# A change to a kernel

A Trainium2 kernel in Tile for eight cores. Each change is traced through the code before it is run; then its result is given, and at the end why.

## The inputs

From the reference program:

~~~python
D_MODEL = 1024
BATCH = 1
SEQ = 1024
DEPTH = 1
HEAD_DIM = 64
D_MIX = D_MODEL
GM_GROUPS = 4
GM_WIDTH = GM_GROUPS * HEAD_DIM
GM_CHUNK = 128
NSA_HEADS = 8
NSA_KV_HEADS = 2
NSA_WIDTH = NSA_HEADS * HEAD_DIM
NSA_KV_WIDTH = NSA_KV_HEADS * HEAD_DIM
CMP_BLOCK = 32
CMP_STRIDE = 16
CMP_HIDDEN = 2 * HEAD_DIM
SLC_BLOCK = 64
N_SLC = 16
WINDOW = 512
Q_BLOCK = 128
N_BRANCH = 3
HG_HEADS = 4
HG_WIDTH = HG_HEADS * HEAD_DIM
HG_CHUNK = 64
N_GROUPS = 4
EXPERTS_PER_GROUP = 4
N_EXPERTS = N_GROUPS * EXPERTS_PER_GROUP
TOP_K = 2
D_EXPERT = 512
IN_SPLITS = (GM_WIDTH, GM_WIDTH, NSA_WIDTH) + (NSA_KV_WIDTH,) * 6 + (N_BRANCH * NSA_HEADS,) + (HG_WIDTH,) * 4
IN_COLS = 2 * GM_WIDTH + NSA_WIDTH + 6 * NSA_KV_WIDTH + N_BRANCH * NSA_HEADS + 4 * HG_WIDTH
DEEPNORM_ALPHA = (2.0 * DEPTH) ** 0.25
DEEPNORM_BETA = (8.0 * DEPTH) ** -0.25
LN_EPS = 1e-5
RMS_EPS = 1e-6
NEG_INF = -1e30
FORCE_SELECT = 1e4
kernel_name = 'hybrid_gmlp_nsa_hgrn2_hmoe_deepnorm'
~~~

The reference program's inputs, by name, type and shape, before any split over the cores:

~~~text
x: bfloat16 [1, 1024, 1024]
w_in: bfloat16 [1, 1024, 2840]
gm_v_gain: bfloat16 [1, 256]
gm_v_bias: bfloat16 [1, 256]
gm_w_s: bfloat16 [1, 4, 128, 128]
gm_b_s: bfloat16 [1, 4, 128]
cmp_pos: bfloat16 [1, 2, 32, 64]
cmp_w1: bfloat16 [1, 2, 2048, 128]
cmp_w2: bfloat16 [1, 2, 128, 64]
nsa_gate_b: bfloat16 [1, 24]
hg_lower: bfloat16 [1, 256]
out_gain: bfloat16 [1, 1024]
w_out: bfloat16 [1, 1024, 1024]
ln1_g: bfloat16 [1, 1024]
ln1_b: bfloat16 [1, 1024]
router_group_w: bfloat16 [1, 1024, 4]
router_group_b: bfloat16 [1, 4]
router_expert_w: bfloat16 [1, 1024, 16]
router_expert_b: bfloat16 [1, 16]
exp_w_gate: bfloat16 [1, 16, 1024, 512]
exp_w_up: bfloat16 [1, 16, 1024, 512]
exp_w_down: bfloat16 [1, 16, 512, 1024]
ln2_g: bfloat16 [1, 1024]
ln2_b: bfloat16 [1, 1024]
~~~

## The kernel

This version passes the check below. Parts that the changes do not touch are left out, as marked.

~~~python
import numpy as np
import ml_dtypes
from concourse import mybir, bass
from concourse.replica_groups import PhysicalAddress, get_dma_mask_from_physical, logical_to_physical_core_id
BF = mybir.dt.bfloat16
F32 = mybir.dt.float32
AF = mybir.ActivationFunctionType
OP = mybir.AluOpType
AX = mybir.AxisListType
G8 = [list(range(8))]
NEG = -1e30
ALPHA = 2.0 ** 0.25
LEVELS = (128, 64, 32, 16, 8, 4, 2)
C_ID, C_PT = 0, 128
C_FL, C_EO = 640, 656
C_CQ, C_CK, C_WQ, C_WK, C_TR, C_CMQ = [672 + 128 * i for i in range(6)]
C_HM = 1440
C_CMK = C_HM + 1024
C_IO = C_CMK + 1024
C_TS, C_ON, C_PR, C_R32, C_T11 = C_IO + 256, C_IO + 384, C_IO + 512, C_IO + 536, C_IO + 568
C_END = C_T11 + 11
Q0, K0, W0, X0, VS0, VW0, G0, SW = 0, 128, 256, 384, 512, 577, 642, 648
NT, NT0 = 11, 8
def _consts():
# ... lines 25 to 45 left out
    pr = np.ones((128, 8, 3), np.float32)
# ... lines 47 to 56 left out
    t[:, C_T11:C_T11 + 11] = 128 * np.arange(11)[None, :]
    return t.astype(ml_dtypes.bfloat16)
def input_shard_spec():
    return {}
def kernel(tc, ins, outs):
    nc = tc.nc
    out = outs[0]
    V, A, P, T, S = nc.vector, nc.scalar, nc.gpsimd, nc.tensor, nc.sync
# ... lines 65 to 69 left out
    from contextlib import ExitStack
    es = ExitStack()
    with es:
        const = es.enter_context(tc.sbuf_pool(name="const", bufs=1))
        es1 = ExitStack()
        ph1 = es1.enter_context(tc.sbuf_pool(name="ph1", bufs=1))
        wk = es1.enter_context(tc.sbuf_pool(name="wk", bufs=2))
        psw = es1.enter_context(tc.psum_pool(name="psw", bufs=5))
        pss = es1.enter_context(tc.psum_pool(name="pss", bufs=3))
        def bank():
            return psw.tile([128, 512], F32, name="bank", tag="bank")
        def big():
            return psb.tile([128, 1024], F32, name="big", tag="big")
        def small(shape=(128, 512), dt=F32):
            return pss.tile(list(shape), dt, name="small", tag="small")
        ct = const.tile([128, C_END], BF, name="ct")
        xown = const.tile([128, 1024], BF, name="xown")
        wbig = const.tile([128, 24576], BF, name="wbig")
        chunks = []
        o_ = 0
        for c0, c1 in ((512, 1024), (1024, 1408), (1408, 1816), (1816, 2328), (2328, 2840), (0, 512)):
            chunks.append((c0, c1, wbig[:, o_:o_ + 8 * (c1 - c0)].rearrange("p (k c) -> p k c", k=8)))
            o_ += 8 * (c1 - c0)
        def win(k, a, b):
            for c0, c1, v in chunks:
                if c0 <= a and b <= c1:
                    return v[:, k, a - c0:b - c0]
            raise ValueError((a, b))
        ident = ct[:, C_ID:C_ID + 128]
        def wload(c0, c1, eng=S):
            v = [v for a, b, v in chunks if (a, b) == (c0, c1)][0]
            eng.dma_start(out=v, in_=w_in[:, c0:c1].rearrange("(k p) c -> p k c", p=128))
        S.dma_start(out=xown[:], in_=ins["x"][0][bass.ds(pid * 128, 128), :])
        A.dma_start(out=ct[:, 0:C_CQ], in_=ctab[:, 0:C_CQ])
        wload(1816, 2328)
        wload(2328, 2840)
        A.dma_start(out=ct[:, C_CQ:C_CMK], in_=ctab[:, C_CQ:C_CMK])
# ... lines 107 to 109 left out
        pos = ph1.tile([32, 128], BF, name="pos")
        S.dma_start(out=pos[:].rearrange("l (w d) -> l w d", w=2), in_=ins["cmp_pos"][0].rearrange("w l d -> l w d"))
        w2 = ph1.tile([128, 2, 64], BF, name="w2")
        S.dma_start(out=w2[:], in_=ins["cmp_w2"][0].rearrange("w h d -> h w d"))
        gb = ph1.tile([128, 3], BF, name="gb")
        S.dma_start(out=gb[:], in_=ins["nsa_gate_b"][0:1, bass.ds(pid * 3, 3)].broadcast_to([128, 3]))
        w1 = ph1.tile([128, 32, 128], BF, name="w1")
        S.dma_start(out=w1[0:64], in_=ins["cmp_w1"][0][0].rearrange("(l d) h -> d l h", d=64))
        ws = ph1.tile([128, 4, 128], BF, name="ws")
        bs = ph1.tile([128, 4], BF, name="bs")
        gvg = ph1.tile([128, 256], BF, name="gvg")
        gvb = ph1.tile([128, 256], BF, name="gvb")
        gain = ph1.tile([128, 5], BF, name="gain")
# ... lines 123 to 129 left out
        xTo = ph1.tile([128, 1024], BF, name="xTo")
# ... lines 131 to 135 left out
        xhl = const.tile([128, 2, 1024], BF, name="xhl")
        V.tensor_scalar(xhl[:, 0, :], xown[:], ALPHA, None, OP.mult)
        V.scalar_tensor_tensor(xhl[:, 1, :], xown[:], ALPHA, xhl[:, 0, :], OP.mult, OP.subtract)
        snd = ph1.tile([128, 8, SW], BF, name="snd")
# ... lines 140 to 143 left out
        half = const.tile([128, 32], F32, name="half")
        P.memset(half[:], -0.5)
        kca = ph1.tile([128, 128], BF, name="kca")
        P.memset(kca[0:64, :], 0.0)
        P.tensor_copy(kca[64:128, :], ct[64:128, C_PT + 384:C_PT + 512])
        hh = ph1.tile([128, 2, 64], BF, name="hh")
        P.memset(hh[:], 0.0)
        vca = ph1.tile([128, 65], BF, name="vca")
        P.memset(vca[:], 0.0)
        P.memset(vca[:, 64:65], 1.0)
        rst = ph1.tile([128, 256], F32, name="rst")
        P.memset(rst[:], 1.0)
        P.memset(rst[:].rearrange("p (j t) -> p j t", j=2)[:, :, 0:1], 0.0)
        def rep(ap, n=4):
            return ap.unsqueeze(1).broadcast_to([ap.shape[0], n, ap.shape[1]])
        def a_proj1():
            ps = small()
            for j in range(4):
                for k in range(8):
                    T.matmul(ps[:, j * 128:(j + 1) * 128], lhsT=win(k, 512 + j * 128, 640 + j * 128), rhs=xt(k), start=(k == 0), stop=(k == 7))
            p3 = ps[:].rearrange("p (j t) -> p j t", j=4)
            A.activation(snd[0:64, 0::2, Q0:Q0 + 128], p3[0:64], AF.Copy, scale=0.125)
            V.tensor_scalar(snd[0:64, 1::2, Q0:Q0 + 128], p3[64:128], 0.125, None, OP.mult)
# ... lines 167 to 194 left out
        def norm_stats(src, n, eps):
            sq = wk.tile([128, 4, 64], F32, name="sq")
            P.tensor_tensor(sq[:, 0:n], src, src, OP.mult)
            ss = wk.tile([128, 8], F32, name="ss")
            V.tensor_reduce(ss[:, 0:n], sq[:, 0:n], AX.X, OP.add)
            V.tensor_scalar(ss[:, 0:n], ss[:, 0:n], 1.0 / 64, eps, OP.mult, OP.add)
            P.tensor_tensor(ss[:, 0:n], ss[:, 0:n], half[:, 0:n], OP.pow)
            return ss[:, 0:n]
        def bc(ap, n):
            return ap.unsqueeze(2).broadcast_to([128, n, 64])
        q2 = ph1.tile([128, 256], BF, name="q2")
        ff = ph1.tile([128, 256], F32, name="ff")
        hio = ph1.tile([128, 2, 4, 64], BF, name="hio")
        k2 = ph1.tile([128, 256], BF, name="k2")
        bn = ph1.tile([128, 256], F32, name="bn")
        ybl = ph1.tile([128, 2, 4, 64], BF, name="ybl")
        gx = ph1.tile([128, 2, 4, 64], BF, name="gx")
        vpid = nc.vector.partition_id()
        flag = ph1.tile([128, 1], F32, name="flag")
        V.tensor_copy(flag[:], ct[:, bass.ds(vpid % 2 + C_EO, 1)])
        cfl = ph1.tile([128, 8], F32, name="cfl")
        V.tensor_copy(cfl[:], ct[:, bass.ds(C_FL + 8 - vpid, 8)])
        def hg_proj():
            ps = small()
            for j in range(4):
                for k in range(8):
                    T.matmul(ps[:, j * 128:(j + 1) * 128], lhsT=win(k, 1816 + j * 128, 1944 + j * 128), rhs=xt(k), start=(k == 0), stop=(k == 7))
            A.copy(q2[:], ps[:, 0:256])
            V.tensor_copy(ff[:], ps[:, 256:512])
            ps = small()
            for k in range(8):
                T.matmul(ps[:], lhsT=xt(k), rhs=win(k, 2328, 2840), start=(k == 0), stop=(k == 7))
            A.copy(hio[:].rearrange("p a h d -> p (a h d)"), ps[:])
        gxf = ph1.tile([128, 512], F32, name="gxf")
        gxt = ph1.tile([128, 512], F32, name="gxt")
        def gm_a():
            ps = small()
            for k in range(8):
                T.matmul(ps[:], lhsT=xt(k), rhs=win(k, 0, 512), start=(k == 0), stop=(k == 7))
            A.copy(gxf[:], ps[:])
            P.tensor_tensor(gxt[:], gxf[:], gxf[:], OP.mult)
        def gm_b():
            V.tensor_scalar(gxt[:], gxt[:], 0.044715, 1.0, OP.mult, OP.add)
            P.tensor_tensor(gxt[:], gxt[:], gxf[:], OP.mult)
        def gm_c():
            A.activation(gxt[:], gxt[:], AF.Tanh, scale=0.7978845608028654)
            A.mul(gxf[:], gxf[:], 0.5)
        def gm_d():
            V.tensor_copy(gx[0:1, 0, 0, 0:1], kca[0:1, 0:1])
            V.scalar_tensor_tensor(gx[:].rearrange("p a h d -> p (a h d)"), gxt[:], 1.0, gxf[:], OP.add, OP.mult)
            V.tensor_reduce(mu[:], gx[:, 1], AX.X, OP.add)
            V.tensor_scalar(mu[:], mu[:], 1.0 / 64, None, OP.mult)
            P.tensor_tensor(gc[:], gx[:, 1], bc(mu[:], 4), OP.subtract)
        mu = ph1.tile([128, 4], F32, name="mu")
        gc = ph1.tile([128, 4, 64], F32, name="gc")
        gvn = ph1.tile([128, 4, 64], BF, name="gvn")
        yg = ph1.tile([128, 4, 64], F32, name="yg")
        def hg_decay():
            sp = wk.tile([128, 256], F32, name="sp", bufs=1)
            A.activation(sp[:], ff[:], AF.Softplus, scale=-1.0)
            V.tensor_tensor_scan(bn[:], rst[:], sp[:], 0.0, OP.mult, OP.add)
            P.tensor_tensor(sp[:], ff[:], sp[:], OP.add)
            A.activation(k2[:], sp[:], AF.Exp, scale=-1.0)
        wl = [ph1.tile([128, 256], BF, name=f"W{l}") for l in range(7)]
        def hg_level(l):
            B = LEVELS[l]
# ... lines 261 to 264 left out
            D3 = v3(wk.tile([128, 256], F32, name="hD")[:])
            P.tensor_tensor(D3[:, :, 0:h], b3[:, :, 0:h], ref, OP.subtract)
            V.tensor_tensor(D3[:, :, h:], ref, b3[:, :, h:], OP.subtract)
            E3 = v3(wk.tile([128, 256], BF, name="hE")[:])
# ... lines 269 to 272 left out
        Eq = ph1.tile([128, 256], BF, name="Eq")
        us = ph1.tile([128, 130], F32, name="us")
        b4 = bn[:].rearrange("p (j t) -> p j t", j=2)
        def hg_state_prep():
            Dk = wk.tile([128, 256], F32, name="hD")
            V.tensor_tensor(Dk[:].rearrange("p (j t) -> p j t", j=2), b4, b4[:, :, 127:128].broadcast_to([128, 2, 128]), OP.subtract)
            Ek = wk.tile([128, 256], BF, name="hE")
            A.activation(Ek[:], Dk[:], AF.Exp)
            kd = wk.tile([128, 256], BF, name="kd", bufs=1)
# ... lines 282 to 286 left out
            kdT = wk.tile([128, 256], BF, name="kdT", bufs=1)
# ... lines 288 to 296 left out
        yh = ph1.tile([128, 4, 64], F32, name="yh")
        def hg_chunk(h):
# ... lines 299 to 301 left out
            am = wk.tile([128, 1024], BF, name="am")
# ... lines 303 to 318 left out
        posT = ph1.tile([128, 32], BF, name="posT")
# ... lines 320 to 322 left out
        pbs = ph1.tile([128, 2], F32, name="pbs")
        def cmp_bias(w):
            r = slice(w * 64, (w + 1) * 64)
            pb = small()
            for l in range(32):
                T.matmul(pb[:, 0:1], lhsT=w1[r, l, :], rhs=posT[r, l:l + 1], start=(l == 0), stop=(l == 31))
            V.tensor_copy(pbs[:, w:w + 1], pb[:, 0:1])
        cmp_bias(0)
        rcva = ph1.tile([128, 8, SW], BF, name="rcva")
        uga = ph1.tile([128, 8, 130], F32, name="uga")
        with tc.collective(replica_groups=G8, shared_outs=[rcva[:], uga[:]], sems=2) as cc_:
            sem, sem2 = cc_.sems
            inc2 = cc_.remote_dma_broadcast_einops(uga[:], us[:], remote_sem=sem2, repeat="R p f -> S p R f")
            inc = cc_.remote_dma_broadcast_einops(rcva[:].bitcast(F32), snd[:].bitcast(F32), remote_sem=sem, rearrange="R p S f -> S p R f")
            cc_.wait_inc(sem, inc, acquire=[rcva[:]])
            cc_.wait_inc(sem2, inc2, acquire=[uga[:]])
        def gate(dst, src):
            P.tensor_copy(dst, src)
        r0 = rcva[0:1, 0, X0:X0 + 1]
        gate(w1[64:65, 0, 0:1], pbs[64:65, 0:1])
        S.dma_start(out=w1[64:128], in_=ins["cmp_w1"][0][1].rearrange("(l d) h -> d l h", d=64))
        gate(ct[0:1, C_CMK:C_CMK + 1], pbs[0:1, 0:1])
        S.dma_start(out=ct[:, C_CMK:], in_=ctab[:, C_CMK:])
# ... lines 346 to 350 left out
        S.dma_start(out=ws[:], in_=ins["gm_w_s"][0].rearrange("g t s -> t g s"))
        S.dma_start(out=gvg[:], in_=ins["gm_v_gain"][0:1, :].broadcast_to([128, 256]))
        S.dma_start(out=gvb[:], in_=ins["gm_v_bias"][0:1, :].broadcast_to([128, 256]))
        xg = nc.dram_tensor("xg", [1024, 1024], BF)
        sc = nc.dram_tensor("sc", [1024, 1024], BF)
        zt = const.tile([128, 1024], BF, name="zt")
        P.memset(zt[:], 0.0)
        wo = const.tile([128, 8, 1024], BF, name="wo")
        lnp = const.tile([128, 4, 1024], BF, name="lnp")
        rw = const.tile([128, 8, 20], BF, name="rw")
        rb = const.tile([128, 20], BF, name="rb")
        ewgu = wbig[:, 0:16384].rearrange("p (e k c) -> p e k c", e=4, k=8)
        ewd = wbig[:, 16384:24576].rearrange("p (e m c) -> p e m c", e=4, m=2)
        def late_loads():
            for d_ in (wo[0:1, 0, 0:1], lnp[0:1, 0, 0:1], lnp[0:1, 1, 0:1], lnp[0:1, 2, 0:1], lnp[0:1, 3, 0:1], rw[0:1, 0, 0:1], rw[0:1, 0, 4:5]):
                gate(d_, r0)
            S.dma_start(out=wo[:], in_=ins["w_out"][0].rearrange("(k p) d -> p k d", p=128))
            for i, n in enumerate(("ln1_g", "ln1_b", "ln2_g", "ln2_b")):
                S.dma_start(out=lnp[:, i, :], in_=ins[n][0:1, :].broadcast_to([128, 1024]))
            with nc.allow_non_contiguous_dma(reason="router"):
                S.dma_start(out=rw[:, :, 0:4], in_=ins["router_group_w"][0].rearrange("(k p) c -> p k c", p=128))
                S.dma_start(out=rw[:, :, 4:20], in_=ins["router_expert_w"][0].rearrange("(k p) c -> p k c", p=128))
            S.dma_start(out=rb[:, 0:4], in_=ins["router_group_b"][0:1, :].broadcast_to([128, 4]))
            S.dma_start(out=rb[:, 4:20], in_=ins["router_expert_b"][0:1, :].broadcast_to([128, 16]))
        def zero_sc():
            S.dma_start(out=sc[:].rearrange("(t p) d -> p t d", p=128), in_=zt[:].unsqueeze(1).broadcast_to([128, 8, 1024]))
        def expert_loads():
            for g in range(4):
                for d_ in (ewgu[0:1, g, 0, 0:1], ewgu[0:1, g, 0, 256:257], ewd[0:1, g, 0, 0:1]):
                    gate(d_, r0)
                ex_ = bass.ds(grp + 4 * g, 1)
                hc = bass.ds(par * 256, 256)
                S.dma_start(out=ewgu[:, g, :, 0:256], in_=ins["exp_w_gate"][0][ex_, :, hc].rearrange("e (k p) c -> p (e k) c", p=128))
                S.dma_start(out=ewgu[:, g, :, 256:512], in_=ins["exp_w_up"][0][ex_, :, hc].rearrange("e (k p) c -> p (e k) c", p=128))
                S.dma_start(out=ewd[:, g], in_=ins["exp_w_down"][0][ex_, hc, :].rearrange("e (k p) c -> p (e k) c", p=128))
        late_loads()
        sb = ph1.tile([128, 2, 64], BF, name="sb")
        dm = ph1.tile([128, 8, 2], F32, name="dm")
        om = ph1.tile([128, 8], F32, name="om")
        um = ph1.tile([128, 7, 2, 64], F32, name="um")
        def st_a():
            cb = cfl[:].unsqueeze(2)
            P.tensor_tensor(um[:].rearrange("p c j v -> p c (j v)"), uga[:, 0:7, 0:128], cfl[:, 0:7].unsqueeze(2).broadcast_to([128, 7, 128]), OP.mult)
            V.tensor_scalar(om[:], cfl[:], -1.0, 1.0, OP.mult, OP.add)
            V.tensor_copy(dm[0:1, 0, 0:1], kca[0:1, 0:1])
            V.tensor_tensor(dm[:], uga[:, :, 128:130], cb.broadcast_to([128, 8, 2]), OP.mult)
            V.tensor_tensor(dm[:], dm[:], om[:].unsqueeze(2).broadcast_to([128, 8, 2]), OP.add)
        def st_b(cs):
            for c in cs:
                for j in range(2):
                    V.scalar_tensor_tensor(um[:, c, j, :], um[:, c - 1, j, :], dm[:, c, j:j + 1], um[:, c, j, :], OP.mult, OP.add)
        def st_c():
            V.tensor_copy(sb[:], um[:, 6])
# ... lines 404 to 407 left out
        ccx = ph1.tile([128, 1024], BF, name="ccx")
        V.tensor_copy(ccx[:].rearrange("p (r t) -> p r t", r=8), rcva[:, :, X0:X0 + 128])
        gt = ph1.tile([128, 8, 3], F32, name="gt")
        V.tensor_tensor(gt[:], rcva[:, :, G0:G0 + 3], gb[:].unsqueeze(1).broadcast_to([128, 8, 3]), OP.add)
        def gelu(dst, x, tmp):
            V.scalar_tensor_tensor(tmp, x, 0.044715, x, OP.mult, OP.mult)
            V.scalar_tensor_tensor(tmp, tmp, 1.0, x, OP.add, OP.mult)
            A.activation(tmp, tmp, AF.Tanh, scale=0.7978845608028654)
            V.scalar_tensor_tensor(dst, tmp, 1.0, x, OP.add, OP.mult)
        def compress(w):
# ... lines 418 to 421 left out
            cx = wk.tile([128, 2, 64], F32, name="cx")
# ... lines 423 to 434 left out
        rv = ph1.tile([128, 1], F32, name="rv")
        P.memset(rv[:], 1.0)
        P.affine_select(out=rv[:], in_=rv[:], pattern=[[0, 1]], compare_op=OP.is_ge, fill=0.0, base=-31, channel_multiplier=1)
        V.tensor_tensor(gt[:, 0, 0:1], gt[:, 0, 0:1], rv[:], OP.mult)
        yT = const.tile([128, 4, 128], BF, name="yT")
        gainf = ph1.tile([128, 5], F32, name="gainf")
        def loc_T(a):
            pt = small((128, 1024), BF)
            for k in range(2):
                T.transpose(pt[:, k * 128:(k + 1) * 128], ybl[:, a].rearrange("p h d -> p (h d)")[:, k * 128:(k + 1) * 128], ident)
            for k in range(2):
                V.tensor_scalar(yT[:, 2 * a + k, :], pt[:, k * 128:(k + 1) * 128], gainf[:, 2 * a + k:2 * a + k + 1], None, OP.mult)
        ssb = ph1.tile([128, 3, 4], F32, name="ssb")
        sqb = ph1.tile([128, 3, 4, 64], F32, name="sqb")
        th = ph1.tile([128, 4, 64], F32, name="th")
        def sq_(i, src):
            P.tensor_tensor(sqb[:, i], src, src, OP.mult)
        def ms_(i, eps):
            V.tensor_reduce(ssb[:, i], sqb[:, i], AX.X, OP.add)
            V.tensor_scalar(ssb[:, i], ssb[:, i], 1.0 / 64, eps, OP.mult, OP.add)
            P.tensor_tensor(ssb[:, i], ssb[:, i], half[:, 0:4], OP.pow)
        def ho_a():
            for q_ in range(2):
                r = slice(q_ * 64, q_ * 64 + 64)
                pi = small()
                for j in range(2):
                    T.matmul(pi[:, j * 64:(j + 1) * 64], lhsT=Eq[r, j * 128:(j + 1) * 128], rhs=sb[r, j, :], start=True, stop=True)
                V.tensor_tensor(yh[:, q_::2, :], yh[:, q_::2, :], pi[:, 0:128].rearrange("p (j d) -> p j d", j=2), OP.add)
            sq_(0, yh[:])
        def ho_b():
            A.activation(th[:], hio[:, 1], AF.Tanh, scale=0.5)
            V.scalar_tensor_tensor(th[:], th[:], 1.0, hio[:, 1], OP.add, OP.mult)
        def ho_c():
            V.tensor_scalar(ssb[:, 0], ssb[:, 0], 0.5, None, OP.mult)
            V.tensor_tensor(yh[:], yh[:], bc(ssb[:, 0], 4), OP.mult)
            V.tensor_tensor(ybl[:, 1], yh[:], th[:], OP.mult)
        wsT = ph1.tile([128, 4, 128], BF, name="wsT")
        def gm_w():
            pw = small((128, 1024), BF)
            for g in range(4):
                T.transpose(pw[:, g * 128:(g + 1) * 128], ws[:, g, :], ident)
            V.tensor_tensor(wsT[:], pw[:, 0:512].rearrange("p (g t) -> p g t", g=4), ct[:, C_TR:C_TR + 128].unsqueeze(1).broadcast_to([128, 4, 128]), OP.mult)
        def gm_e():
            V.tensor_tensor(gvn[:], gc[:], bc(ssb[:, 1], 4), OP.mult)
            P.tensor_tensor(gvn[:], gvn[:], gvg[:].rearrange("p (g d) -> p g d", g=4), OP.mult)
            P.tensor_tensor(gvn[:], gvn[:], gvb[:].rearrange("p (g d) -> p g d", g=4), OP.add)
        def gm_f():
            pz = small()
            for g in range(4):
                T.matmul(pz[:, g * 64:(g + 1) * 64], lhsT=wsT[:, g, :], rhs=gvn[:, g, :], start=True, stop=True)
            V.tensor_tensor(yg[:], pz[:, 0:256].rearrange("p (g d) -> p g d", g=4), bs[:].unsqueeze(2).broadcast_to([128, 4, 64]), OP.add)
            P.tensor_tensor(yg[:], yg[:], gx[:, 0], OP.mult)
        def gm_g():
            V.tensor_copy(ybl[0:1, 0, 0, 0:1], snd2[0:1, 0, 0:1])
            V.tensor_tensor(ybl[:, 0], yg[:], bc(ssb[:, 2], 4), OP.mult)
        ycat = ph1.tile([128, 8, 65], F32, name="ycat")
        P.memset(ycat[:, :, 64:65], 8e-3)
        ybf = ph1.tile([128, 8, 128], BF, name="ybf")
        sq8 = ph1.tile([128, 8], F32, name="sq8")
# ... lines 494 to 511 left out
        def att_max(c):
# ... lines 513 to 515 left out
            mx = wk.tile([128, 2, 2], F32, name="mx")
            mb = wk.tile([128, 3], BF, name="mb")
# ... lines 518 to 531 left out
        def att_exp(c):
            lo = max(0, c - 4)
            p1 = wk.tile([128, 1024], BF, name="p1")
            p2 = wk.tile([128, 768], BF, name="p2")
# ... lines 536 to 548 left out
        def att_out(c, p1, p2):
# ... lines 550 to 558 left out
            cf = wk.tile([128, 3], F32, name="cf")
# ... lines 560 to 564 left out
            jk = wk.tile([128, 65], F32, name="jk")
            A.activation(jk[:], ycat[:, c, :], AF.Square, scale=0.125, accum_out=sq8[:, c:c + 1])
        def att_rs(c):
            P.tensor_tensor(sq8[:, c:c + 1], sq8[:, c:c + 1], half[:, 0:1], OP.pow)
        def att_fin(c):
            V.tensor_scalar(ybf[:, c, :].rearrange("p (a d) -> p a d", a=2), ycat[:, c, 0:64].unsqueeze(1).broadcast_to([128, 2, 64]), sq8[:, c:c + 1], None, OP.mult)
        snd2 = ph1.tile([128, 8, 128], BF, name="snd2")
        rcv = const.tile([128, 8, 128], BF, name="rcv")
        gfl = ph1.tile([128, 1], F32, name="gfl")
        def att_T(cs):
            pt = small((128, 1024), BF)
            for c in cs:
                T.transpose(pt[:, c * 128:(c + 1) * 128], ybf[:, c, :], ident)
            c0, c1 = min(cs), max(cs) + 1
            V.tensor_scalar(snd2[:, c0:c1, :], pt[:, c0 * 128:c1 * 128].rearrange("p (s t) -> p s t", t=128), gfl[:], None, OP.mult)
# ... lines 580 to 582 left out
        def gains():
            V.tensor_copy(gainf[:], gain[:])
            V.tensor_tensor(gfl[:], gainf[:, 4:5], flag[:], OP.mult)
        side = [gains, st_a, gm_a, gm_w, gm_b, expert_loads, gm_c, gm_d, lambda: st_b((1, 2, 3)), lambda: sq_(1, gc[:]), lambda: st_b((4, 5, 6)), st_c, lambda: ms_(1, 1e-5), ho_a, gm_e,
                lambda: ms_(0, 1e-6), ho_b, gm_f, ho_c, lambda: sq_(2, yg[:]), lambda: loc_T(1), lambda: ms_(2, 1e-6)]
        def step(n=1):
            for _ in range(n):
                if side:
                    side.pop(0)()
# ... lines 592 to 625 left out
        py = [bank(), bank()]
# ... lines 627 to 632 left out
        with tc.collective(replica_groups=G8, shared_outs=[rcv[:]], sems=1) as cc_:
            (sem,) = cc_.sems
            inc = cc_.remote_dma_broadcast_einops(rcv[:], snd2[:], remote_sem=sem, rearrange="R p S f -> S p R f")
            cc_.wait_inc(sem, inc, acquire=[rcv[:]])
        rs2 = const.tile([128, 4, 128], BF, name="rs2")
        z1 = const.tile([128, 1024], F32, name="z1")
        st1 = const.tile([128, 2, 6], F32, name="st1")
        V.tensor_tensor(rs2[:], rcv[:, 0::2, :], rcv[:, 1::2, :], OP.add)
        for n in range(2):
            hs = slice(n * 512, (n + 1) * 512)
            for j in range(4):
                T.matmul(py[n][:], lhsT=rs2[:, j, :], rhs=wo[:, 2 + j, hs], start=False, stop=(j == 3))
            V.bn_stats(st1[:, n, :], py[n][:])
        def rstd(st):
            ag = const.tile([128, 2], F32, name=f"ag_{st.tensor.name}")
            V.bn_aggr(ag[:], st.rearrange("p a b -> p (a b)"))
            r_ = const.tile([128, 1], F32, name=f"r_{st.tensor.name}")
            V.tensor_scalar(r_[:], ag[:, 1:2], 1e-5, None, OP.add)
            P.tensor_tensor(r_[:], r_[:], half[:, 0:1], OP.pow)
            return ag[:, 0:1], r_[:]
        m_, r_ = m1_, r1 = rstd(st1[:])
        x1b = const.tile([128, 1024], BF, name="x1b")
        for n in range(2):
            hs = slice(n * 512, (n + 1) * 512)
            V.scalar_tensor_tensor(z1[:, hs], py[n][:], m_, lnp[:, 0, hs], OP.subtract, OP.mult)
        for n in range(2):
            hs = slice(n * 512, (n + 1) * 512)
            V.scalar_tensor_tensor(x1b[:, hs], z1[:, hs], r_, lnp[:, 1, hs], OP.mult, OP.add)
        es1.close()
        psb = es.enter_context(tc.psum_pool(name="psb", bufs=3))
        pss = es.enter_context(tc.psum_pool(name="pss2", bufs=2))
        ph2 = es.enter_context(tc.sbuf_pool(name="ph2", bufs=1, reuse_waits="tile"))
        wk2 = es.enter_context(tc.sbuf_pool(name="wk2", bufs=2))
        x1 = ph2.tile([128, 1024], F32, name="x1")
        ga = ph2.tile([128, 8, 16], F32, name="ga")
        with tc.collective(replica_groups=G8, shared_outs=[xg[:], ga[:]], sems=2) as cc_:
            sem, sem2 = cc_.sems
            inc = cc_.remote_dma_broadcast_einops(xg[:], x1b[:], remote_sem=sem, repeat="R p f -> S (R p) f")
            pt2 = small((128, 1024), BF)
            for k in range(8):
                T.transpose(pt2[:, k * 128:(k + 1) * 128], x1b[:, k * 128:(k + 1) * 128], ident)
            x1T = ph2.tile([128, 1024], BF, name="x1T")
            A.copy(x1T[:, 0:512], pt2[:, 0:512])
            V.tensor_copy(x1T[:, 512:1024], pt2[:, 512:1024])
            pl = small()
            for k in range(8):
                T.matmul(pl[:, 0:20], lhsT=x1T[:, k * 128:(k + 1) * 128], rhs=rw[:, k, :], start=(k == 0), stop=(k == 7))
            lg = ph2.tile([128, 20], F32, name="lg")
            V.tensor_tensor(lg[:], pl[:, 0:20], rb[:], OP.add)
            gm = ph2.tile([128, 8], F32, name="gm")
            oh = ph2.tile([128, 4], F32, name="oh")
            V.tensor_reduce(gm[:, 0:1], lg[:, 0:4], AX.X, OP.max)
            V.tensor_scalar(oh[:], lg[:, 0:4], gm[:, 0:1], None, OP.is_equal)
            ex = ph2.tile([128, 4], F32, name="ex")
            V.tensor_scalar(ex[:], lg[:, 0:4], gm[:, 0:1], None, OP.subtract)
            A.activation(ex[:], ex[:], AF.Exp, accum_out=gm[:, 1:2])
            V.reciprocal(gm[:, 1:2], gm[:, 1:2])
            t4 = ph2.tile([128, 4, 4], F32, name="t4")
            V.tensor_tensor(t4[:], lg[:, 4:20].rearrange("p (g j) -> p g j", g=4), oh[:].unsqueeze(2).broadcast_to([128, 4, 4]), OP.mult)
            le = ph2.tile([128, 4], F32, name="le")
            V.tensor_reduce(le[:], t4[:].rearrange("p g j -> p j g"), AX.X, OP.add)
            m1 = ph2.tile([128, 4], F32, name="m1")
            m2 = ph2.tile([128, 4], F32, name="m2")
            le2 = ph2.tile([128, 4], F32, name="le2")
            V.tensor_reduce(gm[:, 2:3], le[:], AX.X, OP.max)
            V.tensor_scalar(m1[:], le[:], gm[:, 2:3], None, OP.is_equal)
            V.scalar_tensor_tensor(le2[:], m1[:], -1e30, le[:], OP.mult, OP.add)
            V.tensor_reduce(gm[:, 3:4], le2[:], AX.X, OP.max)
            V.tensor_scalar(m2[:], le2[:], gm[:, 3:4], None, OP.is_equal)
            V.tensor_tensor(gm[:, 4:5], gm[:, 3:4], gm[:, 2:3], OP.subtract)
            A.activation(gm[:, 4:5], gm[:, 4:5], AF.Exp)
            V.tensor_scalar(gm[:, 5:6], gm[:, 4:5], 1.0, None, OP.add)
            V.reciprocal(gm[:, 5:6], gm[:, 5:6])
            V.tensor_tensor(gm[:, 5:6], gm[:, 5:6], gm[:, 1:2], OP.mult)
            V.tensor_tensor(gm[:, 6:7], gm[:, 5:6], gm[:, 4:5], OP.mult)
            V.tensor_scalar(m1[:], m1[:], gm[:, 5:6], None, OP.mult)
            V.scalar_tensor_tensor(m1[:], m2[:], gm[:, 6:7], m1[:], OP.mult, OP.add)
            gate = ph2.tile([128, 4, 4], F32, name="gate")
            V.tensor_tensor(gate[:], oh[:].unsqueeze(2).broadcast_to([128, 4, 4]), m1[:].unsqueeze(1).broadcast_to([128, 4, 4]), OP.mult)
            inc2 = cc_.remote_dma_broadcast_einops(ga[:], gate[:].rearrange("p g j -> p (g j)"), remote_sem=sem2, repeat="R p f -> S p R f")
            cc_.wait_inc(sem2, inc2, acquire=[ga[:]])
            cc_.wait_inc(sem, inc, acquire=[xg[:]])
        vgrp = nc.vector.partition_id() // 2
        sel = ph2.tile([128, 32], BF, name="sel")
        V.tensor_scalar(sel[:].rearrange("p (g r o) -> p g r o", g=4, o=1), ga[:].rearrange("p r (g j) -> p g r j", j=4)[:, :, :, bass.ds(vgrp, 1)], 0.0, None, OP.is_gt)
        pcn = small()
        T.matmul(pcn[:, 0:32], lhsT=ct[:, C_TS:C_TS + 128], rhs=sel[:], start=True, stop=True)
        T.matmul(pcn[:, 32:64], lhsT=ct[:, C_ON:C_ON + 128], rhs=sel[:], start=True, stop=True)
        vals = ph2.tile([128, 8, 5], BF, name="vals")
        P.tensor_copy(vals[:, :, 0:3], ct[:, C_PR:C_PR + 24].rearrange("p (r c) -> p r c", c=3))
        gtk = ph2.tile([128, 8], F32, name="gtk")
        V.tensor_reduce(gtk[:].unsqueeze(2), ga[:].rearrange("p r (g j) -> p r j g", j=4)[:, :, bass.ds(vgrp, 1), :], AX.X, OP.add)
        V.tensor_copy(vals[:, :, 3:4], gtk[:].unsqueeze(2))
        V.tensor_tensor(vals[:, :, 4:5], gtk[:].unsqueeze(2), vals[:, :, 3:4], OP.subtract)
        inc_ = ph2.tile([128, 32], F32, name="inc_")
        V.tensor_tensor_scan(inc_[:], ct[:, C_R32:C_R32 + 32], pcn[:, 32:64], 0.0, OP.mult, OP.add)
        cnt = inc_[:].rearrange("p (g r) -> p g r", r=8)[:, :, 7:8].rearrange("p g o -> p (g o)")
        t4b = ph2.tile([128, 4], mybir.dt.int32, name="t4b")
        V.tensor_scalar(t4b[:], cnt, 127.0, None, OP.add)
        V.tensor_scalar(t4b[:], t4b[:], 127, None, OP.bitwise_and)
        w4 = ph2.tile([128, 4], F32, name="w4")
        V.scalar_tensor_tensor(w4[:], cnt, 127.0, t4b[:], OP.add, OP.subtract)
        e4 = ph2.tile([128, 4], F32, name="e4")
        V.tensor_tensor_scan(e4[:], ct[:, C_ON:C_ON + 4], w4[:], 0.0, OP.mult, OP.add)
        b4_ = ph2.tile([128, 4], F32, name="b4_")
        V.tensor_tensor(b4_[:], e4[:], w4[:], OP.subtract)
        eid = ph2.tile([128, NT], mybir.dt.int32, name="eid")
        eif = ph2.tile([128, NT], F32, name="eif")
        io11 = ct[:, C_T11:C_T11 + NT]
        V.tensor_scalar(eif[:], io11, e4[:, 0:1], None, OP.is_ge)
        V.scalar_tensor_tensor(eif[:], io11, e4[:, 1:2], eif[:], OP.is_ge, OP.add)
        V.scalar_tensor_tensor(eid[:], io11, e4[:, 2:3], eif[:], OP.is_ge, OP.add)
        ntl = ph2.tile([128, 1], mybir.dt.int32, name="ntl")
        V.tensor_copy(ntl[:], e4[:, 3:4])
        pos_ = ph2.tile([128, 32], F32, name="pos_")
        V.tensor_tensor(pos_[:], inc_[:], pcn[:, 32:64], OP.subtract)
        V.tensor_tensor(pos_[:], pos_[:], pcn[:, 0:32], OP.add)
        bsl = ph2.tile([128, 4, 8], F32, name="bsl")
        V.tensor_tensor(bsl[:], sel[:].rearrange("p (g r) -> p g r", r=8), b4_[:].unsqueeze(2).broadcast_to([128, 4, 8]), OP.mult)
        b8 = ph2.tile([128, 8], F32, name="b8")
        V.tensor_reduce(b8[:], bsl[:].rearrange("p g r -> p r g"), AX.X, OP.add)
        V.scalar_tensor_tensor(pos_[:], pos_[:], -2048.0, sel[:], OP.add, OP.mult)
        p8 = ph2.tile([128, 8], F32, name="p8")
        V.tensor_reduce(p8[:], pos_[:].rearrange("p (g r) -> p r g", r=8), AX.X, OP.add)
        lowi = ph2.tile([128, 8], mybir.dt.int32, name="lowi")
        low = ph2.tile([128, 8], F32, name="low")
        V.tensor_scalar(lowi[:], p8[:], 2048.0, None, OP.add)
        V.tensor_scalar(lowi[:], lowi[:], 127, None, OP.bitwise_and)
        V.tensor_copy(low[:], lowi[:])
        V.tensor_tensor(b8[:], b8[:], low[:], OP.subtract)
        V.scalar_tensor_tensor(p8[:], p8[:], 2048.0, b8[:], OP.add, OP.add)
        toh = ph2.tile([128, 8, NT], BF, name="toh")
        V.tensor_tensor(toh[:], p8[:].unsqueeze(2).broadcast_to([128, 8, NT]), io11.unsqueeze(1).broadcast_to([128, 8, NT]), OP.is_equal)
        wv = ph2.tile([128, 8, 5, NT], BF, name="wv")
        V.tensor_tensor(wv[:], toh[:].unsqueeze(2).broadcast_to([128, 8, 5, NT]), vals[:].unsqueeze(3).broadcast_to([128, 8, 5, NT]), OP.mult)
        oneh = ph2.tile([128, 8, 128], BF, name="oneh")
        pix = small()
        for r in range(8):
            (V if r > 2 else P).tensor_scalar(oneh[:, r, :], ct[:, C_IO:C_IO + 128], low[:, r:r + 1], None, OP.is_equal)
            T.matmul(pix[:, 0:5 * NT], lhsT=oneh[:, r, :], rhs=wv[:, r].rearrange("p v i -> p (v i)"), start=(r == 0), stop=(r == 7))
        vls = ph2.tile([128, 5, NT], F32, name="vls")
        V.tensor_copy(vls[:].rearrange("p a b -> p (a b)"), pix[:, 0:5 * NT])
        vb = ph2.tile([128, 5 * NT], BF, name="vb")
        A.copy(vb[:], pix[:, 0:5 * NT])
        idg = ph2.tile([128, NT], mybir.dt.int32, name="idg")
        V.scalar_tensor_tensor(idg[:], vls[:, 1, :], 128.0, vls[:, 0, :], OP.mult, OP.add)
        V.tensor_scalar(vls[:, 2, :], vls[:, 2, :], -4096.0, 4096.0, OP.mult, OP.add)
        ids = ph2.tile([128, NT], mybir.dt.int32, name="ids")
        V.tensor_tensor(ids[:], vls[:, 2, :], idg[:], OP.add)
        gsl = ph2.tile([128, NT], F32, name="gsl")
        V.tensor_tensor(gsl[:], vls[:, 3, :], vls[:, 4, :], OP.add)
        V.tensor_scalar(gsl[:], gsl[:], 0.5, None, OP.mult)
        _, ev = nc.values_load_multi_w_load_instructions(eid[0:1, 0:NT], engines=[mybir.EngineType.PE], min_val=0, max_val=3)
        xs = ph2.tile([128, NT0, 1024], BF, name="xs")
        scat = []
        def warm(l_, n):
            pd_ = big()
            for i in range(n):
                T.matmul(pd_[0:l_.shape[1], 0:512], lhsT=l_, rhs=wo[:, 0, 0:512], start=True, stop=True)
        def m_gather(i):
            P.indirect_dma_start(out=xs[:, i % NT0, :], out_offset=None, in_=xg[:], in_offset=bass.IndirectOffsetOnAxis(ap=idg[:, i:i + 1], axis=0))
        def m_tr(i):
            pp = small((128, 1024), BF)
            for k in range(8):
                T.transpose(pp[:, k * 128:(k + 1) * 128], xs[:, i % NT0, k * 128:(k + 1) * 128], ident)
            xT = wk2.tile([128, 1024], BF, name="xT", bufs=3)
            if i == 0:
                A.copy(xT[:, 0:512], pp[:, 0:512])
                V.tensor_copy(xT[:, 512:1024], pp[:, 512:1024])
            else:
                V.tensor_copy(xT[:], pp[:])
            return xT
        def m_up(i, xT):
            pg = big()
            for k in range(8):
                T.matmul(pg[:, 0:512], lhsT=xT[:, k * 128:(k + 1) * 128], rhs=wbig[:, 0:16384].rearrange("p (e kc) -> p e kc", e=4)[:, bass.ds(ev[i], 1), k * 512:(k + 1) * 512].rearrange("p e c -> p (e c)"), start=(k == 0), stop=(k == 7))
            th_ = wk2.tile([128, 256], F32, name="th_")
            A.activation(th_[:], pg[:, 0:256], AF.Tanh, scale=0.5)
            V.scalar_tensor_tensor(th_[:], th_[:], 1.0, pg[:, 0:256], OP.add, OP.mult)
            hb = wk2.tile([128, 256], BF, name="hb")
            V.scalar_tensor_tensor(hb[:], pg[:, 256:512], gsl[:, i:i + 1], th_[:], OP.mult, OP.mult)
            return hb
        def m_down(i, hb):
            ph_ = small((128, 1024), BF)
            for m in range(2):
                T.transpose(ph_[:, m * 128:(m + 1) * 128], hb[:, m * 128:(m + 1) * 128], ident)
            hT = wk2.tile([128, 256], BF, name="hT")
            A.copy(hT[:], ph_[:, 0:256])
            pd = big()
            for n in range(2):
                for m in range(2):
                    T.matmul(pd[:, n * 512:(n + 1) * 512], lhsT=hT[:, m * 128:(m + 1) * 128], rhs=wbig[:, 16384:24576].rearrange("p (e mc) -> p e mc", e=4)[:, bass.ds(ev[i], 1), m * 1024 + n * 512:m * 1024 + n * 512 + 512].rearrange("p e c -> p (e c)"),
                             start=(m == 0), stop=(m == 1))
            ysl = wk2.tile([128, 1024], BF, name="ysl", bufs=3)
            A.copy(ysl[:, 0:512], pd[:, 0:512])
            V.tensor_copy(ysl[:, 512:1024], pd[:, 512:1024])
            h_ = P.indirect_dma_start(out=sc[:], out_offset=bass.IndirectOffsetOnAxis(ap=ids[:, i:i + 1], axis=0), in_=ysl[:], in_offset=None, bounds_check=1023, oob_is_err=False)
            for prev_ in scat:
                tc.declare_no_dep(h_.ins, prev_, reason="every token has one slot on a core: scatters write distinct rows")
            scat.append(h_.ins)
        def m_tiles(ts):
            for i in ts:
# ... lines 835 to 837 left out
                P.memset(zt[0:1, 0:1], 0.0)
                zero_sc()
            if ts[0] == 0:
                warm(vb[:], 5)
            xTs = {ts[0]: m_tr(ts[0])}
            hbs = {}
            for n_, i in enumerate(ts):
# ... lines 845 to 850 left out
        m_tiles(list(range(NT0)))
        nv = nc.values_load(ntl[0:1, 0:1], min_val=0, max_val=128 * NT)
        with tc.If(nv > 128 * NT0):
            scat.clear()
            m_tiles(list(range(NT0, NT)))
        warm(ident, 22)
        for n in range(2):
            hs = slice(n * 512, (n + 1) * 512)
            V.tensor_copy(x1[0:1, n * 512:n * 512 + 1], xs[0:1, NT0 - 1, 0:1])
            V.scalar_tensor_tensor(x1[:, hs], z1[:, hs], r1, lnp[:, 1, hs], OP.mult, OP.add)
            V.tensor_scalar(xhl[:, 0, hs], x1[:, hs], ALPHA, None, OP.mult)
            V.scalar_tensor_tensor(xhl[:, 1, hs], x1[:, hs], ALPHA, xhl[:, 0, hs], OP.mult, OP.subtract)
        yr = ph2.tile([128, 2, 8, 512], BF, name="yr")
        with tc.collective(replica_groups=G8, shared_outs=[yr[:]], sems=2) as cc_:
            incs = []
            for n in range(2):
                incs.append(cc_.remote_dma_broadcast_einops(yr[:, n], sc[:, n * 512:(n + 1) * 512], remote_sem=cc_.sems[n], rearrange="R (S p) f -> S p R f"))
            for n in range(2):
                cc_.wait_inc(cc_.sems[n], incs[n], acquire=[yr[:, n]])
        pr = [small(), small()]
        for n in range(2):
            for i in range(2):
                T.matmul(pr[n][:], lhsT=ident, rhs=xhl[:, i, n * 512:(n + 1) * 512], start=(i == 0), stop=False)
        z2 = ph2.tile([128, 1024], F32, name="z2")
        st2 = ph2.tile([128, 2, 6], F32, name="st2")
        for n in range(2):
            hs = slice(n * 512, (n + 1) * 512)
            for s in range(8):
                T.matmul(pr[n][:], lhsT=ident, rhs=yr[:, n, s, :], start=False, stop=(s == 7))
            V.bn_stats(st2[:, n, :], pr[n][:])
        m_, r_ = rstd(st2[:])
        yfin = ph2.tile([128, 1024], BF, name="yfin")
        for n in range(2):
            hs = slice(n * 512, (n + 1) * 512)
            V.scalar_tensor_tensor(z2[:, hs], pr[n][:], m_, lnp[:, 2, hs], OP.subtract, OP.mult)
        for n in range(2):
            hs = slice(n * 512, (n + 1) * 512)
            V.scalar_tensor_tensor(yfin[:, hs], z2[:, hs], r_, lnp[:, 3, hs], OP.mult, OP.add)
        fin = wo
        with tc.collective(replica_groups=G8, shared_outs=[fin[:]], sems=2) as cc_:
            for arm in tc.SwitchCoreId([mybir.EngineType.Pool]):
                base = arm.logical - arm.logical % 8
                phys = [logical_to_physical_core_id(base + r, arm.node_id_4) for r in range(8)]
                dst = PhysicalAddress.from_phys(phys[0], node_id=arm.node_id_4)
                masks = [get_dma_mask_from_physical(p_, phys[0]) for p_ in phys]
                me = arm.logical % 8
                for n in range(2):
                    hs = slice(n * 512, (n + 1) * 512)
                    if me:
                        cc_.remote_dma(fin[:, me, hs], yfin[:, hs], remote_sem=cc_.sems[n], pid=dst.pnc, routing_id=dst.rid, dma_engine_mask=masks[me])
                if me == 0:
                    cc_.wait_entry_barrier(synchronizes=[fin[:]])
                    for n in range(2):
                        cc_.wait_inc(cc_.sems[n], sum(bin(m).count("1") for m in masks[1:]), acquire=[fin[:, :, n * 512:(n + 1) * 512]])
        for n in range(2):
            hs = slice(n * 512, (n + 1) * 512)
            S.dma_start(out=out[0][0:128, hs], in_=yfin[:, hs])
            S.dma_start(out=out[0][128:1024, hs].rearrange("(r p) d -> p r d", p=128), in_=fin[:, 1:8, hs])
~~~

## The check

Each version is built for the chip and then run in the instruction-level simulator with its race detector on. The run must end, and the outputs must be finite and agree with the reference within bounds. A version can fail by a data race, a semaphore race, a deadlock, NaN or inf, wrong values, a read of memory that it has not written, or a refusal by the build. The simulator fills memory that was never written with NaN and refuses most reads of bytes that still belong to an earlier tile. Tile gives a tile its slot at its first write; tiles of one tag take their slots in the order in which the code first writes them, while other ready work may be reordered; a deadlock over slots is found when the kernel is built. The race detector takes semaphore waits and drains, with what follows from them, as order. Queue order serves between TensorE's matmuls and transposes, except in the row-tile case below; on another engine it does not order a compute instruction's write after an earlier compute instruction's read, whatever the distance. It also counts as data races, when nothing orders them, two engines on one PSUM bank and 32-partition quadrant, reads included; two matmuls from different row tiles of one tiling mode into one bank and quadrant; and two Pool instructions in which different Q7 cores both read or both write the same 16 partitions, the cores being counted from each operand's start partition. A wait on an engine's compute instruction covers its earlier compute instructions. Most reads of SBUF or PSUM bytes last written under another tensor's name are refused, padding included.

## Change 1, to the kernel above

~~~diff
--- before.py
+++ after.py
@@ -79,7 +79,7 @@
         def bank():
             return psw.tile([128, 512], F32, name="bank", tag="bank")
         def big():
-            return psb.tile([128, 1024], F32, name="big", tag="big")
+            return psb.tile([128, 512], F32, name="big", tag="big")
         def small(shape=(128, 512), dt=F32):
             return pss.tile(list(shape), dt, name="small", tag="small")
         ct = const.tile([128, C_END], BF, name="ct")
@@ -659,12 +659,14 @@
             hs = slice(n * 512, (n + 1) * 512)
             V.scalar_tensor_tensor(x1b[:, hs], z1[:, hs], r_, lnp[:, 1, hs], OP.mult, OP.add)
         es1.close()
-        psb = es.enter_context(tc.psum_pool(name="psb", bufs=3))
+        psb = es.enter_context(tc.psum_pool(name="psb", bufs=6))
         pss = es.enter_context(tc.psum_pool(name="pss2", bufs=2))
         ph2 = es.enter_context(tc.sbuf_pool(name="ph2", bufs=1, reuse_waits="tile"))
         wk2 = es.enter_context(tc.sbuf_pool(name="wk2", bufs=2))
         x1 = ph2.tile([128, 1024], F32, name="x1")
         ga = ph2.tile([128, 8, 16], F32, name="ga")
+        le = ph2.tile([128, 8], F32, name="le")
+        P.memset(le[:, 4:8], -3e38)
         with tc.collective(replica_groups=G8, shared_outs=[xg[:], ga[:]], sems=2) as cc_:
             sem, sem2 = cc_.sems
             inc = cc_.remote_dma_broadcast_einops(xg[:], x1b[:], remote_sem=sem, repeat="R p f -> S (R p) f")
@@ -686,27 +688,18 @@
             ex = ph2.tile([128, 4], F32, name="ex")
             V.tensor_scalar(ex[:], lg[:, 0:4], gm[:, 0:1], None, OP.subtract)
             A.activation(ex[:], ex[:], AF.Exp, accum_out=gm[:, 1:2])
-            V.reciprocal(gm[:, 1:2], gm[:, 1:2])
             t4 = ph2.tile([128, 4, 4], F32, name="t4")
             V.tensor_tensor(t4[:], lg[:, 4:20].rearrange("p (g j) -> p g j", g=4), oh[:].unsqueeze(2).broadcast_to([128, 4, 4]), OP.mult)
-            le = ph2.tile([128, 4], F32, name="le")
-            V.tensor_reduce(le[:], t4[:].rearrange("p g j -> p j g"), AX.X, OP.add)
+            V.tensor_reduce(le[:, 0:4], t4[:].rearrange("p g j -> p j g"), AX.X, OP.add)
+            v8 = ph2.tile([128, 8], F32, name="v8")
+            V.max(out=v8[:], in_=le[:])
             m1 = ph2.tile([128, 4], F32, name="m1")
-            m2 = ph2.tile([128, 4], F32, name="m2")
-            le2 = ph2.tile([128, 4], F32, name="le2")
-            V.tensor_reduce(gm[:, 2:3], le[:], AX.X, OP.max)
-            V.tensor_scalar(m1[:], le[:], gm[:, 2:3], None, OP.is_equal)
-            V.scalar_tensor_tensor(le2[:], m1[:], -1e30, le[:], OP.mult, OP.add)
-            V.tensor_reduce(gm[:, 3:4], le2[:], AX.X, OP.max)
-            V.tensor_scalar(m2[:], le2[:], gm[:, 3:4], None, OP.is_equal)
-            V.tensor_tensor(gm[:, 4:5], gm[:, 3:4], gm[:, 2:3], OP.subtract)
-            A.activation(gm[:, 4:5], gm[:, 4:5], AF.Exp)
-            V.tensor_scalar(gm[:, 5:6], gm[:, 4:5], 1.0, None, OP.add)
-            V.reciprocal(gm[:, 5:6], gm[:, 5:6])
-            V.tensor_tensor(gm[:, 5:6], gm[:, 5:6], gm[:, 1:2], OP.mult)
-            V.tensor_tensor(gm[:, 6:7], gm[:, 5:6], gm[:, 4:5], OP.mult)
-            V.tensor_scalar(m1[:], m1[:], gm[:, 5:6], None, OP.mult)
-            V.scalar_tensor_tensor(m1[:], m2[:], gm[:, 6:7], m1[:], OP.mult, OP.add)
+            V.tensor_scalar(m1[:], le[:, 0:4], v8[:, 0:1], None, OP.subtract)
+            A.activation(m1[:], m1[:], AF.Exp)
+            V.scalar_tensor_tensor(m1[:], le[:, 0:4], v8[:, 1:2], m1[:], OP.is_ge, OP.mult, accum_out=gm[:, 2:3])
+            V.tensor_tensor(gm[:, 3:4], gm[:, 1:2], gm[:, 2:3], OP.mult)
+            V.reciprocal(gm[:, 3:4], gm[:, 3:4])
+            V.tensor_scalar(oh[:], oh[:], gm[:, 3:4], None, OP.mult)
             gate = ph2.tile([128, 4, 4], F32, name="gate")
             V.tensor_tensor(gate[:], oh[:].unsqueeze(2).broadcast_to([128, 4, 4]), m1[:].unsqueeze(1).broadcast_to([128, 4, 4]), OP.mult)
             inc2 = cc_.remote_dma_broadcast_einops(ga[:], gate[:].rearrange("p g j -> p (g j)"), remote_sem=sem2, repeat="R p f -> S p R f")
@@ -739,11 +732,12 @@
         eid = ph2.tile([128, NT], mybir.dt.int32, name="eid")
         eif = ph2.tile([128, NT], F32, name="eif")
         io11 = ct[:, C_T11:C_T11 + NT]
-        V.tensor_scalar(eif[:], io11, e4[:, 0:1], None, OP.is_ge)
-        V.scalar_tensor_tensor(eif[:], io11, e4[:, 1:2], eif[:], OP.is_ge, OP.add)
-        V.scalar_tensor_tensor(eid[:], io11, e4[:, 2:3], eif[:], OP.is_ge, OP.add)
+        ge3 = ph2.tile([128, 3, NT], F32, name="ge3")
+        V.tensor_tensor(ge3[:], io11.unsqueeze(1).broadcast_to([128, 3, NT]), e4[:, 0:3].unsqueeze(2).broadcast_to([128, 3, NT]), OP.is_ge)
+        P.tensor_tensor(eif[:], ge3[:, 0, :], ge3[:, 1, :], OP.add)
+        P.tensor_tensor(eid[:], eif[:], ge3[:, 2, :], OP.add)
         ntl = ph2.tile([128, 1], mybir.dt.int32, name="ntl")
-        V.tensor_copy(ntl[:], e4[:, 3:4])
+        P.tensor_copy(ntl[:], e4[:, 3:4])
         pos_ = ph2.tile([128, 32], F32, name="pos_")
         V.tensor_tensor(pos_[:], inc_[:], pcn[:, 32:64], OP.subtract)
         V.tensor_tensor(pos_[:], pos_[:], pcn[:, 0:32], OP.add)
@@ -818,14 +812,14 @@
                 T.transpose(ph_[:, m * 128:(m + 1) * 128], hb[:, m * 128:(m + 1) * 128], ident)
             hT = wk2.tile([128, 256], BF, name="hT")
             A.copy(hT[:], ph_[:, 0:256])
-            pd = big()
+            pd = [big(), big()]
             for n in range(2):
                 for m in range(2):
-                    T.matmul(pd[:, n * 512:(n + 1) * 512], lhsT=hT[:, m * 128:(m + 1) * 128], rhs=wbig[:, 16384:24576].rearrange("p (e mc) -> p e mc", e=4)[:, bass.ds(ev[i], 1), m * 1024 + n * 512:m * 1024 + n * 512 + 512].rearrange("p e c -> p (e c)"),
+                    T.matmul(pd[n][:], lhsT=hT[:, m * 128:(m + 1) * 128], rhs=wbig[:, 16384:24576].rearrange("p (e mc) -> p e mc", e=4)[:, bass.ds(ev[i], 1), m * 1024 + n * 512:m * 1024 + n * 512 + 512].rearrange("p e c -> p (e c)"),
                              start=(m == 0), stop=(m == 1))
             ysl = wk2.tile([128, 1024], BF, name="ysl", bufs=3)
-            A.copy(ysl[:, 0:512], pd[:, 0:512])
-            V.tensor_copy(ysl[:, 512:1024], pd[:, 512:1024])
+            A.copy(ysl[:, 0:512], pd[0][:])
+            V.tensor_copy(ysl[:, 512:1024], pd[1][:])
             h_ = P.indirect_dma_start(out=sc[:], out_offset=bass.IndirectOffsetOnAxis(ap=ids[:, i:i + 1], axis=0), in_=ysl[:], in_offset=None, bounds_check=1023, oob_is_err=False)
             for prev_ in scat:
                 tc.declare_no_dep(h_.ins, prev_, reason="every token has one slot on a core: scatters write distinct rows")
@@ -838,7 +832,7 @@
                 P.memset(zt[0:1, 0:1], 0.0)
                 zero_sc()
             if ts[0] == 0:
-                warm(vb[:], 5)
+                warm(vb[:], 3)
             xTs = {ts[0]: m_tr(ts[0])}
             hbs = {}
             for n_, i in enumerate(ts):
@@ -860,29 +854,28 @@
             V.scalar_tensor_tensor(x1[:, hs], z1[:, hs], r1, lnp[:, 1, hs], OP.mult, OP.add)
             V.tensor_scalar(xhl[:, 0, hs], x1[:, hs], ALPHA, None, OP.mult)
             V.scalar_tensor_tensor(xhl[:, 1, hs], x1[:, hs], ALPHA, xhl[:, 0, hs], OP.mult, OP.subtract)
-        yr = ph2.tile([128, 2, 8, 512], BF, name="yr")
-        with tc.collective(replica_groups=G8, shared_outs=[yr[:]], sems=2) as cc_:
-            incs = []
-            for n in range(2):
-                incs.append(cc_.remote_dma_broadcast_einops(yr[:, n], sc[:, n * 512:(n + 1) * 512], remote_sem=cc_.sems[n], rearrange="R (S p) f -> S p R f"))
-            for n in range(2):
-                cc_.wait_inc(cc_.sems[n], incs[n], acquire=[yr[:, n]])
-        pr = [small(), small()]
-        for n in range(2):
+        cuts = (0, 512, 768, 1024)
+        yr = [ph2.tile([128, 8, cuts[n + 1] - cuts[n]], BF, name=f"yr{n}") for n in range(3)]
+        pr = [small(), small(), big()]
+        pcs = [(n, slice(cuts[n], cuts[n + 1]), pr[n][:, 0:cuts[n + 1] - cuts[n]]) for n in range(3)]
+        with tc.collective(replica_groups=G8, shared_outs=[y_[:] for y_ in yr], sems=3) as cc_:
+            incs = [cc_.remote_dma_broadcast_einops(yr[n][:], sc[:, hs], remote_sem=cc_.sems[n], rearrange="R (S p) f -> S p R f") for n, hs, _ in pcs]
+            for n in range(3):
+                cc_.wait_inc(cc_.sems[n], incs[n], acquire=[yr[n][:]])
+        for n, hs, p_ in pcs:
             for i in range(2):
-                T.matmul(pr[n][:], lhsT=ident, rhs=xhl[:, i, n * 512:(n + 1) * 512], start=(i == 0), stop=False)
+                T.matmul(p_, lhsT=ident, rhs=xhl[:, i, hs], start=(i == 0), stop=False)
         z2 = ph2.tile([128, 1024], F32, name="z2")
-        st2 = ph2.tile([128, 2, 6], F32, name="st2")
-        for n in range(2):
-            hs = slice(n * 512, (n + 1) * 512)
+        st2 = ph2.tile([128, 4, 6], F32, name="st2")
+        for n, hs, p_ in pcs:
             for s in range(8):
-                T.matmul(pr[n][:], lhsT=ident, rhs=yr[:, n, s, :], start=False, stop=(s == 7))
-            V.bn_stats(st2[:, n, :], pr[n][:])
+                T.matmul(p_, lhsT=ident, rhs=yr[n][:, s, :], start=False, stop=(s == 7))
+            for c0 in range(hs.start, hs.stop, 256):
+                V.bn_stats(st2[:, c0 // 256, :], p_[:, c0 - hs.start:c0 - hs.start + 256])
         m_, r_ = rstd(st2[:])
         yfin = ph2.tile([128, 1024], BF, name="yfin")
-        for n in range(2):
-            hs = slice(n * 512, (n + 1) * 512)
-            V.scalar_tensor_tensor(z2[:, hs], pr[n][:], m_, lnp[:, 2, hs], OP.subtract, OP.mult)
+        for n, hs, p_ in pcs:
+            V.scalar_tensor_tensor(z2[:, hs], p_, m_, lnp[:, 2, hs], OP.subtract, OP.mult)
         for n in range(2):
             hs = slice(n * 512, (n + 1) * 512)
             V.scalar_tensor_tensor(yfin[:, hs], z2[:, hs], r_, lnp[:, 3, hs], OP.mult, OP.add)
~~~

### Trace

1. The hunks, in the diff's order.
   - `big()` shrinks from [128, 1024] to [128, 512] F32, that is from two PSUM banks to one.
   - Pool `psb` goes from `bufs=3` to `bufs=6`. `le` becomes [128, 8] in `ph2` with a Pool memset of columns 4:8, ahead of the `xg`/`ga` collective.
   - The router top-2 is rewritten: `V.max` into `v8`, a masked exponential with `accum_out`, one reciprocal, and `oh` scaled in place. `m2` and `le2` go.
   - `eid` comes from `ge3` [128, 3, 11] and two Pool adds; `ntl` is copied on Pool.
   - `m_down` uses two `big()` tiles in place of one.
   - The first `warm` goes from 5 matmuls to 3.
   - The tail is cut at columns (0, 512, 768, 1024): three `yr` tiles, three semaphores, three PSUM tiles, and `st2` [128, 4, 6].

2. PSUM space. Before: 3 × 2 banks in `psb` plus 2 in `pss2`, which is 8. After: 6 × 1 + 2 = 8. The pool holds exactly the banks that a partition has. All accesses to a `big` tile stay inside 512 columns, among them `pd_[0:l_.shape[1], 0:512]`, `pg[:, 0:512]`, `pg[:, 256:512]`, `pd[n][:]`.

3. Can the `big` tag deadlock? One expert tile used to take `pg` (one slot) and `pd` (one slot) out of 3; now it takes 1 + 2 out of 6. The interleaving in `m_tiles` is partly left out. Whatever it is, any set of old tiles that fitted in 3 slots needs at most two new slots each, so at most 6. For the first trip, `warm` takes slot 0 and has no reader; `pg(0)` and the pair for tile 0 follow in write order. `pd[0]` is read by `A.copy` and `pd[1]` by `V.tensor_copy`, on separate banks. Each is freed by its copy, and neither copy needs a later `big`. No cycle arises.

4. `m_down` values: for n=0, `m=0` has `start=True` and `m=1` has `stop=True`, in bank `pd[0]`; n=1 repeats this in `pd[1]`. The weight columns `m * 1024 + n * 512` are unchanged. Each accumulation group owns its bank, so one group's `first_mm` cannot clear the other's bits, which the Trainium skill's PSUM page gives as the hazard.

5. `le`: who writes it before `V.max(out=v8[:], in_=le[:])`? `P.memset(le[:, 4:8], -3e38)` writes 4:8 and `V.tensor_reduce(le[:, 0:4], ...)` writes 0:4. All 8 columns are covered, and -3e38 is finite in fp32. Eight inputs and eight outputs suit a top-8 operation. Pool's write reaches Vector through a tracked dependency on the same tile.

6. `le` reuses bytes from the closed `ph1`. Could Vector's write of 0:4 escape the reuse wait because Pool writes the tile first? `le` follows `x1` (4096 B) and `ga` (512 B) in a fresh pool, over early `ph1` bytes. Vector's write also comes behind `lg`, the transposes of `x1b`, and the first layer norm. Those depend on `rs2`, which depends on the attention results of the old phase, whose operations consumed the compress weights and inputs. The allocation's own reuse wait covers the memset. Nothing printed leaves an old reader outstanding.

7. Router arithmetic. `m1 = le - v8[0]`, then Exp: the maximum gives 1 and the second gives e = exp(second - max). `(le >= v8[1]) * m1` keeps 1 and e, and a sum in `gm[:, 2:3]` gives 1 + e. `gm[:, 1:2]` now holds the unreciprocated sum of exponentials S. `gm[:, 3:4] = S(1+e)`, reciprocated, scales `oh`. Then `gate = oh * m1` gives 1/(S(1+e)) and e/(S(1+e)). The old code made (1/(1+e))·(1/S) and that times e: the same values. `v8` holds exact copies, so `is_ge` selects the second entry exactly.

8. Does the accumulator output sum, and does it need seeding? The Trainium skill describes it as a second instruction that writes the accumulator out, without naming the reduction for this builder call. The existing `accum_out=gm[:, 1:2]` on ScalarE is unseeded too, but that is another engine. A sum is the reading that the code needs; this stays a small uncertainty. The output `m1` over the input `m1` is the same address element for element, with dense fp32 operands.

9. `oh` is scaled after `t4` has read it and before `gate` reads it; Tile tracks both orders. `ga` positivity, used by `sel`, is unchanged apart from rounding.

10. `ge3`: `io11` broadcasts to [128, 3, 11] with multiples of 128 up to 1280, exact in bf16, and `e4[:, 0:3]` broadcasts likewise. Both lie in SBUF and start at partition 0. The sum of three 0/1 rows matches the old `eid`, in 0..3. `eif` is written by Pool and read by Pool on the same partitions, so the same Q7 cores own the bytes. `eid` and `ntl` are SBUF outputs with a cast from integral fp32 values. GpSimd touches no PSUM here. `values_load...` for PE and `values_load(ntl...)` wait on a Pool producer in place of a Vector one, through tile tracking.

11. Tail shapes. The widths are 512, 256 and 256, so the `yr` bytes are 8192 + 4096 + 4096 = 16384, as before. Each broadcast takes `sc[:, hs]` [1024, w] into [128, 8, w], which fits "S p R f". Three semaphores pair one-to-one with three `wait_inc` calls and three acquired tiles, so no wait counts another's increments.

12. Tail PSUM. `pr` is small, small, big: three distinct banks. The `small` tag has two slots and no later `small`; earlier ones are evacuated. `pr[2]` takes a `big` slot after `warm(ident, 22)`, whose writer is also PE. Each `p_` gets two `xhl` matmuls with `start` only at i=0, then eight `yr` matmuls with `stop` at s=7.

13. Statistics. n=0: c0 = 0, 256 write `st2` rows 0 and 1 from `p_[:, 0:256]` and `p_[:, 256:512]`. n=1: c0 = 512, row 2, offset 0. n=2: c0 = 768, row 3. All 4 rows are written before `bn_aggr` over 24 values, with equal counts of 256. A reader on one bank while PE fills another is no collision. `z2` pieces cover 0:1024 before `yfin` reads halves.

14. SBUF growth: `ge3` 132 B, `v8` 32 B, `le` +16 B and `st2` +48 B, less `m2` and `le2`. This is small, and `ph2` stands where the larger `ph1` stood. The shorter `warm` has no consumer.

15. Weighing: no certain fault was found. The riskiest new access is the `accum_out` read of `gm[:, 2:3]`, written by the masked multiply just before `V.tensor_tensor(gm[:, 3:4], gm[:, 1:2], gm[:, 2:3], OP.mult)`. The `le` reuse is closed by `P.memset(le[:, 4:8], -3e38)` and the reduce into 0:4, which together cover what `V.max` reads. The forecast is that the version passes.

Verdict before the run: it passes the check (chance of passing: 82 in 100).

### Result

The version was refused by the build.

~~~text
AssertionError: tensor_tensor on nc.gpsimd: an integer add needs in0, in1 and out of one dtype, got dt.float32, dt.float32 and dt.int32 (neuron-cc: NCC_EBIR028 "Integer TensorTensor operation add requires matching dtypes for all operands"); convert first, or use nc.vector.tensor_tensor
~~~

## Trying a fix

The message refuses a `tensor_tensor` add on `nc.gpsimd` whose in0 and in1 are float32 and whose out is int32. The line is `P.tensor_tensor(eid[:], eif[:], ge3[:, 2, :], OP.add)`: `eif` and `ge3` are F32 tiles and `eid` is declared `mybir.dt.int32`. On Pool a `tensor_tensor` add into an int32 tile needs one dtype in all three. Before the change the sum into `eid` was made by `V.scalar_tensor_tensor`, which that rule does not bind. Step 10 took the cast on output for granted. The add before it, into `eif`, is all F32 and legal, and `P.tensor_copy(ntl[:], e4[:, 3:4])` is a copy, not an add. A repair can make the sum on an engine that may convert on output, or add in F32 and convert apart. The message itself offers `nc.vector.tensor_tensor`; that changes one letter, needs no new tile and keeps `ge3` and the Pool add.

~~~diff
--- before.py
+++ after.py
@@ -736,5 +736,5 @@
         V.tensor_tensor(ge3[:], io11.unsqueeze(1).broadcast_to([128, 3, NT]), e4[:, 0:3].unsqueeze(2).broadcast_to([128, 3, NT]), OP.is_ge)
         P.tensor_tensor(eif[:], ge3[:, 0, :], ge3[:, 1, :], OP.add)
-        P.tensor_tensor(eid[:], eif[:], ge3[:, 2, :], OP.add)
+        V.tensor_tensor(eid[:], eif[:], ge3[:, 2, :], OP.add)
         ntl = ph2.tile([128, 1], mybir.dt.int32, name="ntl")
         P.tensor_copy(ntl[:], e4[:, 3:4])
~~~

Vector adds two F32 operands and writes int32, as `ids` already does from `vls` and `idg`, so the refusal goes. The operands are sums of 0/1 rows, so `eid` stays exact in 0..3. Vector now waits for the Pool add into `eif`, a tracked dependency with no cycle. Space is unchanged. What may still show is a fault later in the build or run: the `accum_out` reduction in the router, or the three-piece tail with all eight PSUM banks in use. Chance of passing: 77 in 100.

The patched version passed the check.

The run confirms that this line was the only one the check refused, with `ge3`, the Pool add into `eif` and the Pool copy into `ntl` kept; the patched version was not run on a chip. The patch cures the fault and gives up one of the two Pool adds for `eid`. The forecast's "two F32 operands and writes int32, as `ids` already does" is false of `ids`: its second input `idg` is int32.

## Why change 1 failed

The deciding rule is the builder's and comes from its message: a Pool `tensor_tensor` add into an int32 tile takes no conversion on the way in or out. The Trainium skill's GPSIMD page gives the neighbouring fact, that an add there is exact and wrapping when both inputs and the output are one 32-bit integer dtype. Before the change the sum was protected by its engine: Vector wrote it, and the write into an integer tile was accepted.

On a chip. The build refuses this version, so no program exists and nothing reaches a chip.

The trace in hindsight. Step 10 went wrong. It reached the failing line and wrote "`eid` and `ntl` are SBUF outputs with a cast from integral fp32 values", treating an add and a copy as alike. It tested memory, values and core ownership, but not whether a Pool add accepts mixed dtypes. The GPSIMD page's condition on the integer add marked such adds as a case apart and should have left the step open. No printed Pool add in the earlier kernel writes an integer tile; its int32 results `eid`, `t4b`, `ntl`, `lowi`, `idg` and `ids` were all written by Vector.

Step 15 then ranked the `accum_out` of `gm[:, 2:3]` as the riskiest access. The patch leaves that line alone, and the patched version passed.

To carry over. When a sum moves from Vector to Pool, compare the dtypes of both inputs and the output: a Pool `tensor_tensor` add into an int32 tile needs all three to be one dtype. So one from float32 into an int32 tile is refused, whereas the same add on Vector, and a Pool `tensor_copy` from float32 to int32, were accepted here.
